# A change to a kernel

A Trainium2 kernel in raw Bass. Each change is traced through the code before it is run; then its result is given, and at the end why.

## The inputs

From the reference program:

~~~python
D_MODEL = 1024
BATCH = 1
SEQ = 1024
DEPTH = 2
DEC_BATCH = 8
DEC_SEQ = 4
PAST_LEN = 2048
PAGE_SIZE = 128
HEAD_DIM = 128
SB_HEADS = 12
BRANCH_WIDTH = 1536
MEM_HEADS = 4
MEM_WIDTH = 512
MIX_WIDTH = 2048
MEM_LEN = 256
POOL_WINDOWS = (2, 4, 8, 16)
POOL_GROUPS = 4
POOL_GROUP_WIDTH = 384
POOL_STATE_LEN = 15
POOL_IN_WIDTH = 4096
SB_IN_WIDTH = 7168
SB_BIAS_INIT = -7.0
Q_BLOCK = 128
RMS_EPS = 1e-6
N_POOL_LAYERS = (DEPTH + 1) // 2
N_SB_LAYERS = DEPTH // 2
kernel_name = "hybrid_pool_stickbreak_memory_decode_step"
_drawn_inputs = setup_inputs
def setup_inputs(seed: int = 0) -> dict:
    key = jax.random.key(seed)
    ks = jax.random.split(key, 21)
    f32 = jnp.float32
    n_pages = PAST_LEN // PAGE_SIZE
    n_used = DEC_BATCH * n_pages
    n_phys = n_used + n_used // 4
    def nrm(k, shape, scale=1.0):
        return jax.random.normal(k, shape, f32) * scale
    page_table = jax.random.permutation(ks[7], n_phys)[:n_used].reshape(DEC_BATCH, n_pages).astype(jnp.int32)
    return {
        "x_prompt": nrm(ks[0], (BATCH, SEQ, D_MODEL)),
        "x_sample": nrm(ks[1], (DEC_BATCH, DEC_SEQ, D_MODEL)),
        "cache_mem_k": nrm(ks[2], (DEPTH, DEC_BATCH, MEM_LEN, MEM_HEADS, HEAD_DIM)),
        "cache_mem_v": nrm(ks[3], (DEPTH, DEC_BATCH, MEM_LEN, MEM_HEADS, HEAD_DIM)),
        "state_pool": nrm(ks[4], (N_POOL_LAYERS, DEC_BATCH, POOL_STATE_LEN, BRANCH_WIDTH)),
        "cache_sb_k": nrm(ks[5], (N_SB_LAYERS, n_phys, PAGE_SIZE, SB_HEADS, HEAD_DIM)),
        "cache_sb_v": nrm(ks[6], (N_SB_LAYERS, n_phys, PAGE_SIZE, SB_HEADS, HEAD_DIM)),
        "page_table": page_table,
        "mem_prompt": nrm(ks[8], (BATCH, MEM_LEN, D_MODEL)),
        "norm_g": 1.0 + nrm(ks[9], (DEPTH, D_MODEL), 0.05),
        "w_in_pool": nrm(ks[10], (N_POOL_LAYERS, D_MODEL, POOL_IN_WIDTH), D_MODEL ** -0.5),
        "w_pool_grp": nrm(ks[11], (N_POOL_LAYERS, POOL_GROUPS, POOL_GROUP_WIDTH, POOL_GROUP_WIDTH), POOL_GROUP_WIDTH ** -0.5),
        "pool_scale": 1.0 + nrm(ks[12], (N_POOL_LAYERS, BRANCH_WIDTH), 0.05),
        "w_in_sb": nrm(ks[13], (N_SB_LAYERS, D_MODEL, SB_IN_WIDTH), D_MODEL ** -0.5),
        "sb_bias": SB_BIAS_INIT + nrm(ks[19], (N_SB_LAYERS, SB_HEADS), 0.3),
        "mem_norm_g": 1.0 + nrm(ks[14], (DEPTH, D_MODEL), 0.05),
        "w_mem_kv": nrm(ks[15], (DEPTH, D_MODEL, 2 * MEM_WIDTH), D_MODEL ** -0.5),
        "mem_q_g": 1.0 + nrm(ks[16], (DEPTH, HEAD_DIM), 0.05),
        "mem_k_g": 1.0 + nrm(ks[17], (DEPTH, HEAD_DIM), 0.05),
        "w_out": nrm(ks[18], (DEPTH, MIX_WIDTH, D_MODEL), MIX_WIDTH ** -0.5),
    }
def setup_inputs(seed=0):
    import zlib
    import numpy as np
    out = dict(_drawn_inputs(seed))
    spreads = {}
    factors = {'cache_sb_k': 3.065, 'pool_scale': 2.769, 'sb_bias': 8.0, 'mem_q_g': 8.0}
    for name, (base, spread) in spreads.items():
        noise = np.random.default_rng([zlib.crc32(name.encode()), seed]).standard_normal(out[name].shape)
        drawn = base * np.exp(spread * noise) if base else spread * noise
        out[name] = __import__('jax').numpy.asarray(drawn.astype(out[name].dtype))
    for name, factor in factors.items():
        out[name] = (out[name] * factor).astype(out[name].dtype)
    return out
~~~

## The kernel

This version passes the check below. Parts that the changes do not touch are left out, as marked.

~~~python
from contextlib import ExitStack
import concourse.bass as bass
from concourse import mybir
F32 = mybir.dt.float32
F32R = mybir.dt.float32r
I32 = mybir.dt.int32
ALU = mybir.AluOpType
ACT = mybir.ActivationFunctionType
AX_X = mybir.AxisListType.X
P = 128
D = 1024
KD = D // P
SEQ = 1024
NB_S, T_S = 8, 4
SAMPLES = NB_S * T_S
T = SEQ + SAMPLES
NT = 3
TT = T // NT
TILES = SEQ // P
# ... lines 20 to 22 left out
MH = 4
MW = MH * HD
MEM = 256
MJ = MEM // P
# ... lines 27 to 41 left out
    def sb(self, name, shape, dt=F32):
        return self.ctx.enter_context(self.nc.sbuf_tensor(self.tag + name, shape, dt, side=self.side))
# ... lines 44 to 56 left out
    pe.matmul(out, stat_hi, mov_lo, start=False, stop=False)
    return pe.matmul(out, stat_lo, mov_hi, start=False, stop=last)
HALF = T // 2
# ... lines 60 to 65 stand in the diff
        self.nc, self.k, self.i, self.src, self.columns, self.n = nc, k, i, src, columns, len(columns)
        self.full, self.lo = [], []
        for n in range(7):
            self.allocate_tokens(n)
        self.w_hi = k.sb("w_hi", [P, RING, K2, P], F32R)
        self.w_full, self.w_lo = self.two_kinds("w_lo", [P, RING, K2, P])
# ... lines 72 to 74 left out
        self.loaded_a, self.combined, self.high, self.rest, self.done, self.copied, self.added = (
            k.sem(n) for n in ("loaded_a", "combined", "high", "rest", "done", "copied", "added"))
        self.t_first, self.t_second, self.t_added, self.t_high, self.t_rest, self.v_second, self.v_added = (
            k.sem(n) for n in ("t_first", "t_second", "t_added", "t_high", "t_rest", "v_second", "v_added"))
# ... lines 79 to 85 stand in the diff
        self.copy_at, self.add_at = {}, {}
        for p, x in self.seq:
            if x in ("P1", "P6") or (p, x) == (0, "P5"):
                self.copy_at[p, x] = 2 * len(self.copy_at)
            if x == "P4":
                self.copy_at[p, x] = 2 * len(self.copy_at)
                self.copy_at[p + 1, "P5"] = 2 * len(self.copy_at)
            if x in ("P2", "P3", "P7"):
                self.add_at[p, x] = 2 * len(self.add_at)
    def two_kinds(self, name, shape):
        full = self.k.sb(f"{name}_full", shape)
        return full, self.nc.alloc_sbuf_tensor_at(f"{self.k.tag}{name}", shape, F32R, offset=self.nc.sbuf_top)
    def allocate_tokens(self, n):
        full, lo = self.two_kinds(f"t_lo{n}", [P, K2, HALF])
        self.full.append(full)
        self.lo.append(lo)
    def raw(self, q, half):
        return self.full[{(0, 0): 0, (1, 0): 1, (1, 1): 2, (0, 1): 3}[q, half]]
# ... lines 104 to 118 stand in the diff
    def bank(self, p, name):
        return self.cbank if name in ("P5", "P3") else self.x[(p + (name == "P2")) % 2]
    def load_b(self, sp, p):
        col = self.columns[p][1]
        if p >= 2:
            sp.wait_ge(self.rest, self.at[p - 2, "P4"] + 1)
        sp.dma_start(self.wb[p % 2], self.src[:, col:col + P].rearrange("(k p) n -> p k n", p=P)
                     ).then_inc(self.loaded_b[p % 2], 16)
    def load_a(self, sp, p):
        col = self.columns[p][0]
        if p:
            sp.wait_ge(self.rest, self.at[p - 1, "P3"] + 1)
        sp.dma_start(self.wa, self.src[:, col:col + P].rearrange("(k p) n -> p k n", p=P)).then_inc(self.loaded_a, 16)
    def loads(self, sp, j):
        if j < len(self.seq):
            p, x = self.seq[j]
            if x == "P3" and p + 1 < self.n:
                self.load_a(sp, p + 1)
            if x == "P4" and p + 2 < self.n:
                self.load_b(sp, p + 2)
    def combine(self, gp, i):
        if i >= len(self.seq):
            return
        p, x = self.seq[i]
        a11, a12, a21, a22 = self.wa[:, 0:K2, :], self.wa[:, K2:KD, :], self.wb[p % 2][:, 0:K2, :], self.wb[p % 2][:, K2:KD, :]
        if x == "P5":
            if i >= RING:
                gp.wait_ge(self.done, 2 * (i - RING) + 2)
            gp.wait_ge(self.loaded_b[p % 2], 16 * (p // 2 + 1))
            gp.tensor_tensor(self.w_full[:, i % RING, :, :], a21, a22, ALU.add).then_inc(self.combined, 1)
        if (p, x) == (0, "P5") or (p and x == "P1"):
            gp.wait_ge(self.combined, 4 * p + 1)
            gp.wait_ge(self.loaded_a, 16 * (p + 1))
            gp.tensor_tensor(a21, a11, a21, ALU.subtract).then_inc(self.combined, 1)
        if x == "P6":
            gp.wait_ge(self.combined, 4 * p + 2)
            gp.wait_ge(self.rest, self.at[p, "P1"] + 1)
            gp.tensor_tensor(a11, a22, a21, ALU.subtract).then_inc(self.combined, 1)
        if x == "P3":
            gp.wait_ge(self.combined, 4 * p + 3)
            gp.wait_ge(self.rest, self.at[p, "P2"] + 1)
            gp.tensor_tensor(a12, a12, a11, ALU.subtract).then_inc(self.combined, 1)
    def source(self, i):
        p, x = self.seq[i]
        if x == "P5":
            return self.w_full[:, i % RING, :, :]
        return {"P1": self.wa[:, 0:K2, :], "P6": self.wa[:, 0:K2, :], "P2": self.wa[:, K2:KD, :], "P3": self.wa[:, K2:KD, :],
                "P7": self.wb[p % 2][:, 0:K2, :], "P4": self.wb[p % 2][:, K2:KD, :]}[x]
    def round(self, act, i):
        if i >= len(self.seq):
            return
        p, x = self.seq[i]
        if i >= RING:
            act.wait_ge(self.done, 2 * (i - RING) + 2)
        if x in ("P1", "P2"):
            act.wait_ge(self.loaded_a, 16 * (p + 1))
        elif x == "P4":
            act.wait_ge(self.loaded_b[p % 2], 16 * (p // 2 + 1))
        else:
            act.wait_ge(self.combined, 4 * p + {"P5": 1, "P6": 3, "P3": 4, "P7": 2}[x])
        act.activation(self.w_hi[:, i % RING, :, :], self.source(i), ACT.Copy).then_inc(self.high, 1)
    def remainder(self, dve, i):
        if i >= len(self.seq):
            return
        dve.wait_ge(self.high, i + 1)
        dve.tensor_tensor(self.w_lo[:, i % RING, :, :], self.source(i), self.w_hi[:, i % RING, :, :].bitcast(F32),
                          ALU.subtract).then_inc(self.rest, 1)
    def token_columns(self, t):
        return slice(max(t * P - HALF, 0), t * P - HALF + (P if t < TILES else SAMPLES))
    def token_first(self, dve, t):
        b11, b12, t1 = (self.full[n][:, :, self.token_columns(t)] for n in (0, 3, 5))
# ... lines 190 to 196 stand in the diff
        eng.wait_ge(second, n)
        eng.tensor_tensor(t4, b21, t2, ALU.subtract).then_inc(added, 1)
    def token_fetch(self, sp, tok, t, cols=slice(0, HALF)):
        sp.dma_start(self.full[t][:, :, cols], tok[t, :, :, cols].rearrange("k p t -> p k t")
                     ).then_inc(self.fetched[7 if (t, cols.start) == (0, SUB) else t], 16)
    def token_high(self, act, t, cols=slice(0, HALF)):
        if self.i:
            act.wait_ge(self.fetched[7 if (t, cols.start) == (0, SUB) else t], 16)
        else:
# ... lines 206 to 231 stand in the diff
        p, x = self.seq[i]
        pe.wait_ge(self.rest, i + 1)
# ... lines 234 to 240 stand in the diff
                pe.wait_ge(self.added, self.add_at[p - 1, "P2"] + n + 1)
            if x == "P2" and p:
                pe.wait_ge(self.copied, self.copy_at[p - 1, "P4"] + n + 1)
            if x in ("P6", "P3", "P7"):
                pe.wait_ge(self.copied, self.copy_at[p, {"P6": "P1", "P3": "P5", "P7": "P6"}[x]] + n + 1)
            if x == "P4":
                pe.wait_ge(self.added, self.add_at[p, "P7"] + n + 1)
            out, cols = self.bank(p, x)[n][:, 0:SUB], slice(n * SUB, (n + 1) * SUB)
            for kk in range(K2):
                w_hi, w_lo = self.w_hi[:, i % RING, kk, :], self.w_lo[:, i % RING, kk, :]
                t_hi, t_lo = self.hi[t][:, kk, cols], self.lo[t][:, kk, cols]
                pe.matmul(out, w_hi, t_hi, start=kk == 0 and x in ("P1", "P2", "P5"), stop=False, skip_group_check=True)
                pe.matmul(out, w_hi, t_lo, start=False, stop=False, skip_group_check=True)
                ins = pe.matmul(out, w_lo, t_hi, start=False, stop=kk == K2 - 1, skip_group_check=True)
            ins.then_inc(self.done, 1)
    def copy(self, act, p, x, target, func):
        for n in range(2):
            act.wait_ge(self.done, 2 * self.at[p, x] + n + 1)
            act.activation(target[:, n * SUB:(n + 1) * SUB], self.bank(p, x)[n][:, 0:SUB], func).then_inc(self.copied, 1)
    def add(self, dve, p, x, target):
        for n in range(2):
            dve.wait_ge(self.done, 2 * self.at[p, x] + n + 1)
            dve.wait_ge(self.copied, self.copy_at[p, {"P2": "P1", "P3": "P6", "P7": "P5"}[x]] + n + 1)
            part = target[:, n * SUB:(n + 1) * SUB]
            dve.tensor_tensor(part, self.bank(p, x)[n][:, 0:SUB], part, ALU.add).then_inc(self.added, 1)
def setup_phase(nc, c, A):
    with ExitStack() as ctx:
# ... lines 268 to 276 left out
        with nc.Block() as block:
# ... lines 278 to 315 left out
            def _(dve):
# ... lines 317 to 321 left out
                for g, w in enumerate(WINDOWS):
# ... lines 323 to 329 left out
def token_parts(t):
    at = t * P
# ... lines 332 to 334 left out
    return [x for x in ((0, at, 0, cut), (1, at + cut - HALF, cut, P - cut)) if x[3]]
def front_phase(nc, c, A, O, S, q, source):
    with ExitStack() as ctx:
# ... lines 338 to 362 left out
        s = {n: k.sem(n) for n in (
            "gl squared mean root inv normed turned hi lo ml msq mmean mroot minv mnormed mturned mkept mkept2 whi wlo thi tlo "
            "freed made ksq kmean kroot kinv kout kturned ktev vout stored").split()}
# ... lines 366 to 368 left out
        tiles = lambda g: slice(2 * g, min(2 * g + 2, N))
        with nc.Block() as block:
            @block.sync
            def _(sp):
# ... lines 373 to 384 left out
                def outputs(i):
# ... lines 386 to 389 left out
                    sp.wait_ge(s["vout"], MJ * (i + 1))
# ... lines 391 to 420 left out
                sp.wait_ge(s["stored"], 2 * 5 * 16)
            @block.gpsimd
            def _(gp):
# ... lines 424 to 434 stand in the diff
                    act.wait_ge(xl[t % NX], 32 * (t // NX + 1))
                    if t:
# ... lines 437 to 443 left out
                def evacuate(t):
# ... lines 445 to 447 left out
                    ins.then_inc(s["hi"], 1)
# ... lines 449 to 487 left out
                def values(i):
                    if i:
                        act.wait_ge(s["stored"], 5 * 16)
                    for j in range(MJ):
                        act.wait_ge(s["made"], 8 * i + 7 + j)
                        act.activation(mv[:, j, :], mb[2 + j][:, :], ACT.Copy).then_inc(s["vout"], 1)
# ... lines 494 to 536 left out
                evacuate(5)
                weights(7)
                key_squares(1)
# ... lines 540 to 563 stand in the diff
                    dve.wait_ge(s["squared"], tiles(g).stop)
                    dve.tensor_scalar(ss[:, 1, tiles(g)], ss[:, 0, tiles(g)], 1.0 / D, EPS, ALU.mult, ALU.add
                                      ).then_inc(s["mean"], 1)
# ... lines 567 to 577 left out
                def evacuate(t):
# ... lines 579 to 581 left out
                    ins.then_inc(s["lo"], 1)
                def first_sum(t):
                    dve.wait_ge(s["hi"], t + 1)
                    dve.wait_ge(s["lo"], t + 1)
# ... lines 586 to 669 left out
                inverse(4)
                evacuate(6)
                normed(8)
# ... lines 673 to 679 stand in the diff
                first_sum(7)
# ... lines 681 to 694 stand in the diff
                def memory_turned(n):
                    if n >= 2:
                        pe.wait_ge(s["mkept2"] if n % 2 else s["mkept"], 1)
# ... lines 698 to 702 left out
                def product(n):
                    i, kind, half = n // 4, n % 4 // 2, n % 2
                    pe.wait_ge(s["wlo"], n + 1)
                    if half == 0 and i:
                        pe.wait_ge(s["vout"] if kind else s["kout"], MJ)
                    for kk in range(KD):
                        if n % 4 == 0:
                            pe.wait_ge(s["tlo"], KD * i + kk + 1)
                        for j in range(MJ):
                            ins = product3(pe, mb[2 * kind + j][:, half * WC:(half + 1) * WC], mT_hi[:, kk, j * P:(j + 1) * P],
                                           mT_lo[:, kk, j * P:(j + 1) * P], w_hi[slot(n)][:, kk, :], w_lo[slot(n)][:, kk, :],
                                           kk == 0, kk == KD - 1)
                            if kk == KD - 1:
                                ins.then_inc(s["made"], 1)
                        if n == 3 and kk < KD - 1:
                            ins.then_inc(s["freed"], 1)
# ... lines 719 to 731 left out
                def turn(t):
                    pe.wait_ge(s["normed"], t + 1)
                    for half, free in enumerate((s["hi"], s["lo"])):
# ... lines 735 to 748 left out
                product(0)
                product(1)
                turn(2)
                product(2)
                turn(3)
                product(3)
                keys_turned(0)
                turn(4)
                product(4)
                turn(5)
                product(5)
                turn(6)
                product(6)
                turn(7)
                product(7)
                keys_turned(1)
# ... lines 765 to 772 stand in the diff
    CT = R // 4
    SIZE = 4 * (MH * T + NB_S * MH * CT + 64 + MH * MEM)
    PAGES = (5, 4)
    def __init__(self, nc, k, c, A, S, i):
        self.nc, self.c, self.A, self.S, self.i = nc, c, A, S, i
        self.at = nc.sbuf_top - self.BELOW[i] - self.SIZE
        self.kl = [k.sem(f"kl{n}") for n in range(self.PAGES[i])]
        self.ql, self.rl, self.padded, self.ol, self.tail = (k.sem(n) for n in ("ql", "rl", "padded", "ol", "tail"))
    def place(self, tag):
        place = lambda name, shape, at: self.nc.alloc_sbuf_tensor_at(f"{tag}{self.i}_{name}", shape, F32,
                                                                     offset=self.at + 4 * MH * MEM + at)
# ... lines 784 to 843 left out
def pool_phase(nc, c, A, O, S, q, memory):
    with ExitStack() as ctx:
# ... lines 846 to 873 left out
        with nc.Block() as block:
            @block.sync
            def _(sp):
# ... lines 877 to 900 left out
                for i, (p, x) in enumerate(q.seq):
                    q.loads(sp, i + AHEAD - 1)
                    if x == "P4" and p < 4:
# ... lines 904 to 906 left out
                        sp.wait_ge(q.added, q.add_at[p, "P7"] + 2)
                        sp.wait_ge(q.copied, q.copy_at[p, "P4"] + 2)
                        for blk in range(2):
                            sp.dma_start(S[f"{kind}0"][h + blk], whole[homes[p][blk]]).then_inc(mst[p], 16)
                    if (p, x) == (4, "P5"):
                        squares.store(sp, S["rs0"])
                    for n in range(1, GROUPS):
                        if (p, x) == (first(n), "P2"):
                            finish_group(n - 1)
                            load_group(n)
                sp.wait_ge(q.rest, len(q.seq))
# ... lines 918 to 922 left out
                sp.wait_ge(q.done, 2 * len(q.seq))
# ... lines 924 to 932 left out
            def _(gp):
                def keep(n, m):
                    p, blk = first(n) + m // 2, m % 2
                    gp.wait_ge(q.added, q.add_at[p, "P7" if blk else "P3"] + 2)
# ... lines 937 to 943 left out
                for j in range(6, AHEAD + 1):
                    q.combine(gp, j)
                for i, (p, x) in enumerate(q.seq):
                    q.combine(gp, i + AHEAD + 1)
                    if (p, x) in ((0, "P4"), (1, "P4")):
                        for blk in range(2):
                            gp.wait_ge(q.added, q.add_at[p, "P7"] + 2)
                            gp.wait_ge(q.copied, q.copy_at[p, "P4"] + 2)
                            squares.square(gp, 2 * p + blk, whole[homes[p][blk]])
                    for n in range(GROUPS):
                        if (p, x) == (first(n), "P7"):
                            keep(n, 0)
                        if (p, x) == (first(n), "P4"):
                            keep(n, 1)
                        if (p, x) == (first(n) + 1, "P7"):
                            keep(n, 2)
                gp.wait_ge(q.done, 2 * len(q.seq))
                memory.pad(gp)
            @block.scalar
            def _(act):
                def begin(p):
# ... lines 965 to 973 left out
                    if p >= first(1) and (p - 4) % 3 == 0:
                        act.wait_ge(s["mready"], 9 * ((p - 4) // 3))
# ... lines 976 to 982 stand in the diff
                    q.round(act, i + AHEAD)
                    kind_a, _, kind_b, _ = POOL_KINDS[p]
                    if x == "P5" and p == 0:
                        begin(0)
                    if x == "P1":
                        q.copy(act, p, x, part(p, 0, 0), ACT.Copy)
                    if x == "P6":
                        q.copy(act, p, x, part(p, 0, 1), ACT.Copy)
                    if (p, x) == (3, "P6"):
                        squares.root(act)
                    if x == "P4":
                        q.copy(act, p, x, part(p, 1, 0), ACT.Silu if p in gates else ACT.Copy)
                        if p in gates:
                            act.wait_ge(q.added, q.add_at[p, "P7"] + 2)
# ... lines 997 to 1001 left out
                    q.tokens_scalar(act, i + 1)
            @block.vector
            def _(dve):
# ... lines 1005 to 1014 left out
                def pool_part(n, m, level):
                    window = WINDOWS[order[n]]
                    if level == 0:
# ... lines 1018 to 1022 left out
                        dve.wait_ge(q.added, q.add_at[p, "P7" if blk else "P3"] + 2)
                        if blk:
                            dve.wait_ge(q.copied, q.copy_at[p, "P4"] + 2)
# ... lines 1026 to 1045 left out
                def mix(n):
# ... lines 1047 to 1051 left out
                    for m in range(GB):
                        for u in range(NT):
                            dve.wait_ge(s["mready"], 9 * n + 3 * m + u + 1)
                            g = order[n]
                            dve.scalar_tensor_tensor(out=gate[:, m, unit(u)], in0=aux[(3 * m + u + 1) % 2][:, 0:TT],
# ... lines 1057 to 1063 stand in the diff
                    for n in range(1, GROUPS):
                        if (p, x) == (first(n), "P1"):
                            mix(n - 1)
                    q.remainder(dve, i + AHEAD)
                    if x == "P2":
                        q.add(dve, p, x, part(p, 0, 0))
                    if x == "P3":
                        q.add(dve, p, x, part(p, 0, 1))
                    if (p, x) in ((3, "P1"), (3, "P3")):
                        (squares.mean if x == "P1" else squares.scale)(dve, aux[1])
                    if x == "P7":
                        q.add(dve, p, x, part(p, 1, 1))
                    q.tokens_vector(dve, i + 1)
                    for n in range(GROUPS):
                        if (p, x) == (first(n), "P6"):
                            history(n)
                        at = i - q.at[first(n), "P4"]
# ... lines 1081 to 1084 left out
            def _(pe):
# ... lines 1086 to 1113 left out
                for i, (p, x) in list(enumerate(q.seq))[2:]:
                    q.product(pe, i)
                    if (p, x) in ((1, "P6"), (2, "P6")):
                        squares.sums(pe, 2 * p - 2, aux[1])
                    if (p, x) in ((1, "P7"), (2, "P7")):
                        squares.sums(pe, 2 * p - 1, aux[1])
                    for n in range(GROUPS):
                        if n and (p, x) == (first(n), "P1"):
                            group(n - 1)
                        if (p, x) == (first(n), "P2"):
                            turn_state(n)
                group(GROUPS - 1)
def memory_attention_phase(nc, c, A, O, S, yT, i, hctx, following, memory):
    hctx.close()
    following.allocate()
    with ExitStack() as ctx:
# ... lines 1130 to 1132 left out
        assert nc.sbuf_top == memory.at
# ... lines 1134 to 1162 left out
        s.update({n: k.sem(n) for n in names})
# ... lines 1164 to 1416 left out
        self.at = self.nc.sbuf_top
    def rounded(self, name, shape, at):
        return self.nc.alloc_sbuf_tensor_at(f"ar{self.i}_{name}", shape, F32R, offset=self.at + at)
class OutAhead:
    def __init__(self, nc, ctx, c, A, S, i, arena):
        self.k, self.c, self.A, self.S, self.i, self.arena = Kit(nc, ctx, f"of{i}_", "right"), c, A, S, i, arena
        self.order = list(range(KM)) if i == 0 else list(range(10)) + [12, 13, 14, 15, 10, 11]
        self.early, self.late = [([(0, 4), (4, 8), (8, 12)], (12, 16)), ([(0, 5), (5, 10), (12, 16)], (10, 12))][i]
# ... lines 1425 to 1448 left out
        for at in range(SPLIT):
# ... lines 1450 to 1454 left out
        for at in range(SPLIT, RAW):
# ... lines 1456 to 1466 left out
    def high(self, act, t):
# ... lines 1468 to 1471 left out
        if SPLIT <= n < SPLIT + len(self.early):
            act.wait_ge(self.yl, 16 * len(self.early))
# ... lines 1474 to 1486 left out
class NormTurned:
    def __init__(self, nc, k, c, A, S, begun):
        self.c, self.A, self.S, self.x1, self.tok = c, A, S, S["x1"], S["tok"]
# ... lines 1490 to 1501 left out
        self.at = {t: n for n, t in enumerate(self.order)}
# ... lines 1503 to 1519 left out
    def store(self, sp, t):
        n, cut, wide = self.at[t], self.cut(t), self.width(t)
        if t <= 4:
            sp.wait_ge(self.hi, n + 1)
            sp.wait_ge(self.lo, n + 1)
            w = cut or wide
            for h in range(2):
                sp.dma_start(self.tok[h, :, :, t * P:t * P + w].rearrange("k p t -> p k t"),
                             self.stage[:, K2 * h:K2 * h + K2, 0:w]).then_inc(self.stored, 16)
# ... lines 1529 to 1572 left out
    def evacuate(self, eng, t, half):
# ... lines 1574 to 1579 left out
        if half:
            eng.tensor_copy(to, of).then_inc(self.lo, 1)
        else:
            eng.activation(to, of, ACT.Copy).then_inc(self.hi, 1)
    def sums(self, dve, t):
# ... lines 1585 to 1589 left out
        dve.wait_ge(self.hi, n + 1)
        dve.wait_ge(self.lo, n + 1)
# ... lines 1592 to 1597 left out
def out_phase(nc, c, A, S, i, source, target, sample_in, sample_out, begun):
    with ExitStack() as ctx:
# ... lines 1600 to 1613 left out
        s = {n: k.sem(n) for n in "yl yhi ylo ready added xsl made sadded stored".split()}
# ... lines 1615 to 1619 left out
        with nc.Block() as block:
            @block.sync
            def _(sp):
# ... lines 1623 to 1645 left out
                for t in range(N):
# ... lines 1647 to 1656 left out
                    sp.wait_ge(s["added"], 2 * t + 2)
# ... lines 1658 to 1674 left out
            def _(act):
# ... lines 1676 to 1688 left out
                for t in range(N):
                    if norm:
                        act.wait_ge(s["added"], 2 * t + 2)
# ... lines 1692 to 1705 left out
            def _(dve):
# ... lines 1707 to 1719 left out
                for t in range(N):
# ... lines 1721 to 1725 left out
                    for half in range(2):
                        dve.wait_ge(s["ready"], 2 * t + half + 1)
                        a = x[:, t % 2, half * 512:(half + 1) * 512]
                        dve.tensor_tensor(a, bank[2 * (t % 2) + half][:, :], a, ALU.add).then_inc(s["added"], 1)
# ... lines 1730 to 1744 left out
            def _(pe):
# ... lines 1746 to 1758 left out
                for t in range(N):
                    if t:
                        pe.wait_ge(s["ylo"], t + 1)
                    else:
                        pe.wait_ge(begun.ylo, len(begun.early))
                    if t >= 2:
                        pe.wait_ge(s["added"], 2 * (t - 1))
                    for at, kk in enumerate(begun.order):
# ... lines 1767 to 1770 left out
                        if t == 0:
                            for early in range(at + 1 if at else 0, min(at + 2, KM)):
                                sample_product(early)
# ... lines 1774 to 1776 left out
                        for half in range(2):
                            n = slice(half * 512, (half + 1) * 512)
# ... lines 1779 to 1785 left out
def in_phase(nc, c, A, O, S, q, memory):
    with ExitStack() as ctx:
# ... lines 1788 to 1800 left out
        turns = [p for p, (kind, h) in enumerate(kinds) if kind in ("k", "v")]
        gates = [p for p, (kind, h) in enumerate(kinds) if kind in ("gate", "mg")]
        stored = lambda p: sum(kinds[o][0] != "v" for o in range(p % 2, p, 2))
        weights_at = lambda i: {0: (4,), 1: (5, 6), 2: (7, 8), 3: (9, 10)}.get(i, (i + AHEAD,))
        place = lambda p, blk, half: stage[:, p % 2, blk, half * HALF:(half + 1) * HALF]
        with nc.Block() as block:
            @block.sync
            def _(sp):
# ... lines 1809 to 1816 left out
                                 ).then_inc(rl[r % 2], 16)
                memory.place("mp")
                q.load_a(sp, 0)
# ... lines 1820 to 1826 stand in the diff
                    q.token_fetch(sp, S["tok"], t)
                for j in range(AHEAD - 1):
                    q.loads(sp, j)
                for i, (p, x) in enumerate(q.seq):
                    q.loads(sp, i + AHEAD - 1)
                    kind, h = kinds[p]
                    if x == "P4":
                        if p in gates:
                            sp.wait_ge(s["gated"], 2 * gates.index(p) + 2)
                        sp.wait_ge(q.added, q.add_at[p, "P7"] + 2)
                        sp.wait_ge(q.copied, q.copy_at[p, "P4"] + 2)
# ... lines 1838 to 1843 left out
                    if x == "P2" and p - 1 in turns:
                        store_rows(2 * turns.index(p - 1) + 1)
                    if (p, x) == (4, "P5"):
                        squares.store(sp, S["rs1"])
                    if (p, x) == (q.n - 1, "P1"):
                        sp.wait_ge(q.rest, len(q.seq))
                        for b in range(3):
                            memory.keys(sp, b)
                    if (p, x) == (q.n - 1, "P6"):
# ... lines 1853 to 1855 left out
                    if (p, x) == (q.n - 1, "P3"):
# ... lines 1857 to 1862 left out
            def _(gp):
                for j in range(AHEAD + 1):
                    q.combine(gp, j)
                for i, (p, x) in enumerate(q.seq):
                    q.combine(gp, i + AHEAD + 1)
                    if (p, x) in ((0, "P4"), (1, "P4")):
                        for blk in range(2):
                            gp.wait_ge(q.added, q.add_at[p, "P7"] + 2)
                            gp.wait_ge(q.copied, q.copy_at[p, "P4"] + 2)
                            squares.square(gp, 2 * p + blk, stage[:, p % 2, blk, :])
                gp.wait_ge(q.done, 2 * q.at[q.n - 1, "P6"] + 2)
                memory.pad(gp)
            @block.scalar
            def _(act):
                def first(p):
# ... lines 1878 to 1882 left out
                            act.wait_ge(s["turned"], 6 * turns.index(p - 2) + 6)
                    q.copy(act, p, "P5", place(p, 1, 1), ACT.Copy)
                q.round(act, 0)
# ... lines 1886 to 1894 stand in the diff
                        q.round(act, j)
                    gate = p in gates
                    if x == "P5" and p == 0:
                        first(0)
                    if x == "P1":
                        q.copy(act, p, x, place(p, 0, 0), ACT.Copy)
                    if (p, x) == (3, "P6"):
                        squares.root(act)
                    if x == "P6":
                        q.copy(act, p, x, place(p, 0, 1), ACT.Copy)
                    if x == "P4":
                        q.copy(act, p, x, place(p, 1, 0), ACT.Silu if gate else ACT.Copy)
                        if gate:
                            act.wait_ge(q.added, q.add_at[p, "P7"] + 2)
# ... lines 1909 to 1912 left out
                    q.tokens_scalar(act, i + 1)
            @block.vector
            def _(dve):
# ... lines 1916 to 1923 left out
                    dve.wait_ge(s["turned"], 3 * r + 3)
                    dve.tensor_copy(new[:, r % 2, :], aux[0][0:SAMPLES, 0:P]).then_inc(s["rowed"], 1)
                q.remainder(dve, 0)
# ... lines 1927 to 1935 stand in the diff
                        q.remainder(dve, j)
                    if x == "P2":
                        q.add(dve, p, x, place(p, 0, 0))
                        if p - 1 in turns:
                            new_out(2 * turns.index(p - 1) + 1)
                    if x == "P3":
                        q.add(dve, p, x, place(p, 0, 1))
                    if (p, x) in ((3, "P1"), (3, "P3")):
                        (squares.mean if x == "P1" else squares.scale)(dve, aux[1])
                    if x == "P7":
                        q.add(dve, p, x, place(p, 1, 1))
                    q.tokens_vector(dve, i + 1)
                    if x == "P5" and p - 1 in turns:
                        rows_out(2 * turns.index(p - 1))
                    if x == "P4" and p in turns:
                        new_out(2 * turns.index(p))
                    if x == "P1" and p - 1 in turns:
                        rows_out(2 * turns.index(p - 1) + 1)
            @block.tensor
            def _(pe):
                def turn_rows(r):
                    p, blk = turns[r // 2], r % 2
                    pe.wait_ge(q.added, q.add_at[p, "P7" if blk else "P3"] + 2)
                    if blk:
                        pe.wait_ge(q.copied, q.copy_at[p, "P4"] + 2)
# ... lines 1961 to 1973 left out
                for i, (p, x) in enumerate(q.seq):
                    q.product(pe, i)
                    if (p, x) in ((1, "P6"), (2, "P6")):
                        squares.sums(pe, 2 * p - 2, aux[1])
                    if (p, x) in ((1, "P7"), (2, "P7")):
                        squares.sums(pe, 2 * p - 1, aux[1])
                    if x == "P5" and p - 1 in turns:
                        turn_rows(2 * turns.index(p - 1))
                    if x == "P4" and p in turns:
                        turn_new(2 * turns.index(p))
                    if x == "P1" and p - 1 in turns:
                        turn_rows(2 * turns.index(p - 1) + 1)
                    if x == "P2" and p - 1 in turns:
# ... lines 1987 to 2004 left out
class StickAhead:
    def __init__(self, nc, ctx, c, A, O, S, arena, out):
        self.arena, self.out = arena, out
        self.k, self.c, self.A, self.O, self.S = Kit(nc, ctx, "bf_", "right"), c, A, O, S
    def allocate(self):
# ... lines 2010 to 2022 left out
        self.paged, self.scored, self.rest, self.queried, self.added = (
            k.sem(n) for n in ("paged", "scored", "rest", "queried", "added"))
# ... lines 2025 to 2034 left out
        at = (u // 8) * PAGES + PG * group(u)[0] + x
# ... lines 2036 to 2039 left out
        i, at = value_page(n)
# ... lines 2041 to 2045 left out
        A, S = self.A, self.S
# ... lines 2047 to 2061 left out
    def fetch_rest(self, sp):
        O, S = self.O, self.S
# ... lines 2064 to 2066 left out
        sp.dma_start(self.kn[:, :, :], S["kT"][:, :, SEQ:T].rearrange("h p t -> p h t")).then_inc(self.added, 16)
        sp.dma_start(self.qn[:, :, :], S["qT"][:, :, SEQ:T].rearrange("h p t -> p h t")).then_inc(self.added, 16)
        sp.dma_start(self.vn[:, :], O["sbv_s"][0].rearrange("b t h d -> (b t) (h d)")).then_inc(self.added, 16)
# ... lines 2070 to 2073 left out
def stick_phase(nc, c, A, O, S, begun):
# ... lines 2075 to 2140 left out
    with ExitStack() as ctx:
# ... lines 2142 to 2174 left out
        vout = k.ps("vout")
# ... lines 2176 to 2190 left out
        with nc.Block() as block:
# ... lines 2192 to 2295 left out
            def _(act):
# ... lines 2297 to 2351 left out
                def values_out(i):
# ... lines 2353 to 2355 left out
                    act.activation(vev[:, :], vout[:, 0:VC], ACT.Copy).then_inc(s["ve"], 1)
# ... lines 2357 to 2388 left out
            def _(dve):
# ... lines 2390 to 2405 left out
                def exponent(t):
                    n = steps[t][4]
                    lo = 512 - n
# ... lines 2409 to 2413 left out
                def output(t):
# ... lines 2415 to 2420 left out
                    cols = slice(ch * 512, (ch + 1) * 512)
                    dve.tensor_tensor(gh[:, h % 2, cols], obank[:, :], gh[:, h % 2, cols], ALU.mult).then_inc(s["oev"], 1)
# ... lines 2423 to 2480 left out
                def new_output():
                    dve.wait_ge(s["nz"], 3)
                    dve.tensor_copy(onew[:, :, :], new(vout)).then_inc(s["nout"], 1)
# ... lines 2484 to 2506 left out
                def sample_output(i):
# ... lines 2508 to 2511 left out
                    cols = slice(i * T_S, (i + 1) * T_S)
                    dve.tensor_tensor(onew[:, :, cols], vout[:, 0:HEADS * T_S].rearrange(
                        "p (h t) -> p h t", h=HEADS), onew[:, :, cols], ALU.add).then_inc(s["so"], 1)
# ... lines 2515 to 2550 left out
            def _(pe):
# ... lines 2552 to 2658 left out
                def new_tokens(m):
                    if m == 0:
                        pe.wait_ge(begun.added, 48)
# ... lines 2662 to 2696 left out
    S = {n: nc.dram_tensor(f"scratch_{n}", shape, F32, kind="Internal").ap() for n, shape in (
        ("yT0", (16, P, T)), ("yT1", (16, P, T)), ("x1", (T, D)), ("qT", (HEADS, P, T)), ("kT", (HEADS, P, T)),
        ("gT", (HEADS, P, T)), ("mkT", (2, P, MH * MEM)), ("mq0", (MH, P, T)), ("mg0", (MH, P, T)), ("mq1", (MH, P, T)),
        ("mg1", (MH, P, T)), ("rs0", (P, QuerySquares.COLUMNS)), ("tok", (7, K2, P, HALF)), ("rs1", (P, QuerySquares.COLUMNS)))}
# ... lines 2701 to 2703 left out
             "before": k.sb("before", [P, P]), "neg": k.sb("neg", [P, P]),
# ... lines 2705 to 2769 left out
~~~

## The check

Each version is built for the chip and then run in the instruction-level simulator with its race detector on. The run must end, and the outputs must be finite and agree with the reference within bounds. A version can fail by a data race, a semaphore race, a deadlock, NaN or inf, wrong values, a read of memory that it has not written, or a refusal by the build. The simulator fills memory that was never written with NaN and refuses most reads of bytes that still belong to an earlier tile.

## Change 1, to the kernel above

~~~diff
--- before.py
+++ after.py
@@ -60,6 +60,7 @@
 SUB = HALF // 2
 K2 = KD // 2
 RING, AHEAD = 8, 7
+EARLY = (0, 1, 5)
 class Quads:
     TOKENS = {"P1": 0, "P2": 1, "P3": 2, "P4": 6, "P5": 5, "P6": 4, "P7": 3}
     def __init__(self, nc, k, c, i, src, columns):
@@ -79,7 +80,7 @@
         self.fetched = [k.sem(f"fetched{n}") for n in range(8)] if i else None
         self.seq = []
         for p in range(self.n):
-            self.seq += [(p, x) for x in ("P1", "P2", "P5", "P6", "P3", "P7")] if p == 0 else (
+            self.seq += [(p, x) for x in ("P1", "P5", "P2", "P6", "P3", "P7")] if p == 0 else (
                 [(p, "P5"), (p - 1, "P4")] + [(p, x) for x in ("P1", "P2", "P6", "P3", "P7")])
         self.seq.append((self.n - 1, "P4"))
         self.at = {x: i for i, x in enumerate(self.seq)}
@@ -104,15 +105,15 @@
     def allocate_early(self):
         size = 4 * K2 * HALF
         self.early = [self.nc.alloc_sbuf_tensor_at(f"{self.k.tag}t_hi{n}", [P, K2, HALF], F32R,
-                                                   offset=self.nc.sbuf_top - size * (n + 1)) for n in range(2)]
-        self.hi = self.early + [None] * 5
+                                                   offset=self.nc.sbuf_top - size * (at + 1)) for at, n in enumerate(EARLY)]
+        self.hi = [dict(zip(EARLY, self.early)).get(n) for n in range(7)]
     def allocate_rest(self):
         if self.i == 0:
-            for n in range(2):
+            for n in EARLY:
                 self.k.sb(f"t_hi{n}_place", [P, K2, HALF], F32R)
-        places = {n: self.k.sb(f"t_hi{n}", [P, K2, HALF], F32R) for n in ((4, 2, 3, 5, 6) if self.i == 0 else (0, 1, 4, 2, 3, 5, 6))}
+        places = {n: self.k.sb(f"t_hi{n}", [P, K2, HALF], F32R) for n in (0, 1, 5, 4, 2, 3, 6) if self.i or n not in EARLY}
         if self.i == 0:
-            places.update(enumerate(self.early))
+            places.update(zip(EARLY, self.early))
         self.hi = [places[n] for n in range(7)]
     def allocate_banks(self, k):
         self.x, self.cbank, self.aux = [k.ps("x", 2), k.ps("y", 2)], k.ps("c", 2), k.ps("aux", 2)
@@ -190,7 +191,7 @@
         dve.tensor_tensor(t1, b12, b11, ALU.subtract).then_inc(self.t_first, 1)
     def token_others(self, eng, t):
         b21, b22, t1, b12, t2, t4 = (self.full[n][:, :, self.token_columns(t)] for n in (1, 2, 5, 3, 4, 6))
-        second, added, n = (self.t_second, self.t_added, t - 3) if t < 7 else (self.v_second, self.v_added, t - 6)
+        second, added, n = (self.t_second, self.t_added, t - 3) if t < TILES else (self.v_second, self.v_added, 1)
         eng.wait_ge(self.t_first, t - 3)
         eng.tensor_tensor(t2, b22, t1, ALU.subtract).then_inc(second, 1)
         eng.tensor_tensor(b12, b22, b12, ALU.subtract).then_inc(added, 1)
@@ -206,26 +207,22 @@
             if t == 5 and cols.start == 0:
                 act.wait_ge(self.t_first, TILES - 3)
             if t == 4:
-                act.wait_ge(self.t_second, 3)
-                act.wait_ge(self.v_second, 2)
+                act.wait_ge(self.t_second, 4)
+                act.wait_ge(self.v_second, 1)
             if t in (2, 3, 6):
-                act.wait_ge(self.t_added, 6)
-                act.wait_ge(self.v_added, 4)
+                act.wait_ge(self.t_added, 8)
+                act.wait_ge(self.v_added, 2)
         act.activation(self.hi[t][:, :, cols], self.full[t][:, :, cols], ACT.Copy).then_inc(self.t_high, 1)
     def token_rest(self, dve, t, n, cols=slice(0, HALF)):
         dve.wait_ge(self.t_high, n)
         dve.tensor_tensor(self.lo[t][:, :, cols], self.full[t][:, :, cols], self.hi[t][:, :, cols].bitcast(F32), ALU.subtract
                           ).then_inc(self.t_rest, 1)
+    def token_halves(self, t):
+        return [(t, slice(n * SUB, (n + 1) * SUB)) for n in range(2)]
     def tokens_scalar(self, act, i):
-        if i == 0:
-            for n in range(2):
-                self.token_high(act, 5, slice(n * SUB, (n + 1) * SUB))
         for t in {1: (4,), 2: (2,), 3: (3,), 4: (6,)}.get(i, ()):
             self.token_high(act, t)
     def tokens_vector(self, dve, i):
-        if i == 0:
-            for n in range(2):
-                self.token_rest(dve, 5, n + 4, slice(n * SUB, (n + 1) * SUB))
         for t, n in {1: ((4, 6),), 2: ((2, 7),), 3: ((3, 8),), 4: ((6, 9),)}.get(i, ()):
             self.token_rest(dve, t, n)
     def product(self, pe, i):
@@ -234,7 +231,7 @@
         t = self.TOKENS[x]
         for n in range(2):
             if p == 0:
-                pe.wait_ge(self.t_rest, {"P1": n + 1, "P2": 3, "P5": n + 4, "P6": 6, "P3": 7, "P7": 8, "P4": 9}[x])
+                pe.wait_ge(self.t_rest, {"P1": n + 1, "P5": n + 3, "P2": 5, "P6": 6, "P3": 7, "P7": 8, "P4": 9}[x])
             if x == "P5" and p:
                 pe.wait_ge(self.added, self.add_at[p - 1, "P3"] + n + 1)
             if x == "P1" and p:
@@ -424,11 +421,10 @@
                 q.token_others(gp, 4)
                 q.token_others(gp, 5)
                 gp.wait_ge(s["made"], 12)
-                for j in range(3):
+                for j in range(6):
                     q.combine(gp, j)
                 q.token_others(gp, 6)
-                for j in range(3, 6):
-                    q.combine(gp, j)
+                q.token_others(gp, 7)
             @block.scalar
             def _(act):
                 def squares(t):
@@ -540,24 +536,25 @@
                 root(4)
                 evacuate(6)
                 act.wait_ge(s["made"], 12)
-                for j in range(2):
+                for j in range(3):
                     q.round(act, j)
                 key_root(1)
                 act.wait_ge(s["wlo"], 8)
                 act.wait_ge(s["hi"], 5)
-                for n in range(2):
-                    q.token_high(act, 0, slice(n * SUB, (n + 1) * SUB))
+                for t, cols in q.token_halves(0):
+                    q.token_high(act, t, cols)
                 evacuate(7)
-                q.round(act, 2)
-                act.wait_ge(s["lo"], 5)
-                q.token_high(act, 1)
+                q.round(act, 3)
                 evacuate(8)
+                for t, cols in q.token_halves(5):
+                    q.token_high(act, t, cols)
                 values(1)
                 keys_turned(1)
-                q.round(act, 3)
                 act.wait_ge(s["made"], 14)
                 for j in range(4, 6):
                     q.round(act, j)
+                act.wait_ge(s["lo"], 5)
+                q.token_high(act, 1)
             @block.vector
             def _(dve):
                 def mean(g):
@@ -673,7 +670,7 @@
                 key_mean(1)
                 first_sum(6)
                 key_inverse(1)
-                for j in range(2):
+                for j in range(3):
                     q.remainder(dve, j)
                 key_normed(1)
                 evacuate(7)
@@ -681,14 +678,13 @@
                 evacuate(8)
                 first_sum(8)
                 dve.wait_ge(q.t_first, TILES - 3)
-                for n in range(2):
-                    q.token_rest(dve, 0, n + 1, slice(n * SUB, (n + 1) * SUB))
-                q.token_others(dve, 7)
+                for n, (t, cols) in enumerate(q.token_halves(0)):
+                    q.token_rest(dve, t, n + 1, cols)
+                q.remainder(dve, 3)
                 q.token_others(dve, 8)
-                dve.wait_ge(q.t_added, 6)
-                dve.wait_ge(q.v_added, 4)
-                q.token_rest(dve, 1, 3)
-                for j in range(2, 6):
+                for n, (t, cols) in enumerate(q.token_halves(5)):
+                    q.token_rest(dve, t, n + 3, cols)
+                for j in range(4, 6):
                     q.remainder(dve, j)
             @block.tensor
             def _(pe):
@@ -765,8 +761,9 @@
                 turn(8)
                 pe.wait_ge(s["hi"], N)
                 pe.wait_ge(s["lo"], N)
-                for j in range(2):
-                    q.product(pe, j)
+                q.product(pe, 0)
+                pe.wait_ge(s["vout"], 2 * MJ)
+                q.product(pe, 1)
 class MemoryAhead:
     BELOW = (KM * SAMPLES * 4 + 4 * KD * KU * 4, KM * SAMPLES * 4 + 4 * KD * KU * 4 + 4 * (4 * BW + 128 + 4 * SEQ))
     R = NB_S * MH * T_S
@@ -976,7 +973,6 @@
                     if p >= first(1) and (p - 4) % 3 == 1:
                         act.wait_ge(s["ystored"], 16 * GB * ((p - 4) // 3))
                     q.copy(act, p, "P5", part(p, 1, 1), ACT.Copy)
-                q.tokens_scalar(act, 0)
                 for j in range(6, AHEAD):
                     q.round(act, j)
                 for i, (p, x) in enumerate(q.seq):
@@ -1057,7 +1053,9 @@
                                                      scalar=c["vec"][:, 32 + GB * g + m:33 + GB * g + m],
                                                      in1=gate[:, m, unit(u)], op0=ALU.mult, op1=ALU.mult
                                                      ).then_inc(s["mixed"], 1)
-                q.tokens_vector(dve, 0)
+                dve.wait_ge(q.t_added, 8)
+                dve.wait_ge(q.v_added, 2)
+                q.token_rest(dve, 1, 5)
                 for j in range(6, AHEAD):
                     q.remainder(dve, j)
                 for i, (p, x) in enumerate(q.seq):
@@ -1820,7 +1818,7 @@
                 for n in range(2):
                     q.token_fetch(sp, S["tok"], 0, slice(n * SUB, (n + 1) * SUB))
                 q.load_b(sp, 0)
-                for t in (1, 5):
+                for t in (5, 1):
                     q.token_fetch(sp, S["tok"], t)
                 q.load_b(sp, 1)
                 for t in (4, 2, 3, 6):
@@ -1886,9 +1884,10 @@
                 for n in range(2):
                     q.token_high(act, 0, slice(n * SUB, (n + 1) * SUB))
                 q.round(act, 1)
+                for t, cols in q.token_halves(5):
+                    q.token_high(act, t, cols)
+                q.round(act, 2)
                 q.token_high(act, 1)
-                q.round(act, 2)
-                q.tokens_scalar(act, 0)
                 q.round(act, 3)
                 for i, (p, x) in enumerate(q.seq):
                     for j in weights_at(i):
@@ -1927,9 +1926,10 @@
                 for n in range(2):
                     q.token_rest(dve, 0, n + 1, slice(n * SUB, (n + 1) * SUB))
                 q.remainder(dve, 1)
-                q.token_rest(dve, 1, 3)
+                for n, (t, cols) in enumerate(q.token_halves(5)):
+                    q.token_rest(dve, t, n + 3, cols)
                 q.remainder(dve, 2)
-                q.tokens_vector(dve, 0)
+                q.token_rest(dve, 1, 5)
                 q.remainder(dve, 3)
                 for i, (p, x) in enumerate(q.seq):
                     for j in weights_at(i):
~~~

### Trace

1. The diff, in order.
 - `EARLY = (0, 1, 5)` is new.
 - Trip 0 of `seq` becomes P1, P5, P2, P6, P3, P7.
 - `allocate_early`/`allocate_rest` give high tiles 0, 1 and 5 early places.
 - `token_others`: tiles 4 to 7 count on `t_second`/`t_added`, tile 8 on `v_*`.
 - `token_high`: thresholds become 4/1 and 8/2.
 - `token_halves` is new, and the i == 0 branches of `tokens_scalar`/`tokens_vector` go.
 - `product`: new `t_rest` thresholds.
 - Front GpSimd: six combines, then `token_others` 6 and 7.
 - Front ScalarE and VectorE: tokens reordered, token 5 brought in, token 1's remainder taken out.
 - Front TensorE: P1, a wait on `vout`, then P5.
 - Pool phase: `tokens_scalar(act, 0)` goes; VectorE gets two waits and token 1's remainder.
 - In phase: the fetches and the three token steps are reordered.

2. `seq`. New positions are P1=0, P5=1, P2=2, P6=3, P3=4, P7=5. `combine(1)` adds a21+a22 into `w_full` slot 1 (`combined` 1), then a21 = a11-a21 (2). `combine(3)` waits `combined` 2 and `rest` 1. `combine(4)` waits `combined` 3 and `rest >= at[0, "P2"] + 1` = 3. `copy_at` and `add_at` are rebuilt from `seq`, and P1 still precedes P6 and P2 precedes P3. `wait_ge(self.added/copied, ...)` at p=0 uses P5 copied before P3 (the `begin(0)` on x == "P5"). ScalarE then meets P1, P5 in that order, and `copy_at` numbers them in the same order: 0 and 2. The indices agree.

3. Could the six combines deadlock? GpSimd passes `made` 12, then `combine(1)`. `combine(3)` needs `remainder(0)`; `combine(4)` needs `remainder(2)`. ScalarE rounds 0, 1, 2 need `loaded_a` and `combined` 1. VectorE's `for j in range(3): q.remainder` follows `first_sum(6)`. `round(3)` needs `combined` 3, which needs only `rest` 1. No later instruction on those queues is needed by an earlier one, judged on printed lines. The load lines are left out. No cycle appears.

4. TensorE order in the front phase. The second product, now P5, writes `cbank` instead of `x[1]`. Before it stands `pe.wait_ge(s["vout"], 2 * MJ)` = 4. `values(1)` raises `vout` to 4 after `made` 15 and 16, which PE issues earlier, so no hang follows. The front bank placement is left out; the added wait covers the value banks' readers.

5. Token semaphores. ScalarE raises `t_high`: token 0 halves 1, 2; token 5 halves 3, 4; token 1 gives 5. VectorE waits n+1 = 1, 2; n+3 = 3, 4; then 5 in the pool phase. `product` waits P1: 1, 2; P5: 3, 4; P2: 5; P6: 6. The in phase does the same, with `fetched` semaphores per token. All numbers agree.

6. `token_others` counts. GpSimd runs t = 4, 5, 6, 7 with n = 1, 2, 3, 4, giving `t_second` 4 and `t_added` 8. VectorE runs t = 8 with n = 1, giving `v_second` 1 and `v_added` 2. The thresholds 4/1 and 8/2 are exactly the totals, so token 4 (t2) and tokens 2, 3, 6 are rounded only after all five tiles.

7. Which buffer does each remainder overwrite? `two_kinds` makes `full` with `sb` and then `lo` at `offset=self.nc.sbuf_top`. The early places at `sbuf_top - size * (at + 1)`, later reserved by `sb`, show the stack growing downwards, so `sbuf_top` after `sb` is the start of `full`. Thus `lo[n]` is the same bytes as `full[n]`, and `token_rest(t)` destroys `full[t]` in place. Every reader of `full[t]` must be finished before it.

8. Token 0: `full[0]` is b11, read by `token_first`. `dve.wait_ge(q.t_first, TILES - 3)` = 5 precedes the remainder. Closed.

9. Token 1: `full[1]` is b21, read by `t4 = b21 - t2`. The remainder now stands in the pool phase behind `q.t_added` 8 and `q.v_added` 2, all ten additions. Closed.

10. Token 5: `full[5]` is t1, written by `token_first` and read by `eng.tensor_tensor(t2, b22, t1, ALU.subtract).then_inc(second, 1)` for each of t = 4..8. Its remainder used to run in the pool phase through `q.tokens_vector(dve, 0)`, after VectorE had passed `t_added` 6 and `v_added` 4 in the front phase. It now runs in the front phase as `q.token_rest(dve, t, n + 3, cols)` straight after `q.token_others(dve, 8)`. Is there still a wait for GpSimd's tiles 6 and 7?

11. The chain into that write: `token_rest` waits `t_high` 3 or 4. ScalarE raises these in `token_high(5, ...)`, whose only dependency of its own is `t_first` 5: `if t == 5 and cols.start == 0`. `t_first` counts the writes of t1, not its reads. The `t_second` wait is under `if t == 4`, and the `t_added` wait under `if t in (2, 3, 6)`. VectorE's `token_others(8)` waits `t_first` 5 and its own `v_second`. Neither names GpSimd's tiles.

12. Could `remainder(3)` before it order GpSimd indirectly? It waits `high` 4, raised by `round(3)`, which waits `combined` 3, raised by `combine(3)`. GpSimd's order is `combine(0..5)`, then `token_others(6)`, then `token_others(7)`. `combine(3)` lies before both, so its completion says nothing of them. `round(0..2)` and `remainder(0..2)` reach back no later than `combine(1)`.

13. The bytes: `token_columns(6)` is 768-528 = 240 to 368, and `token_columns(7)` is 368 to 496. The first half of the remainder writes columns 0 to 264, overlapping tile 6 in 240 to 264. The second writes 264 to 528, overlapping tile 6 in 264 to 368 and all of tile 7. GpSimd reads these through `full[5]`, on all 128 partitions, while VectorE may already have replaced t1 with its remainder. The Trainium skill, on the architecture, says engines run in parallel and are ordered only by semaphores. GpSimd also waits for nothing that VectorE does after its remainder, so neither direction is ordered.

14. ScalarE's `token_high(5)` only reads t1, as GpSimd does, so that pair is harmless. High tile 5 goes to the third early place, 8448 bytes per partition further down; what the front phase keeps there is left out. `t_first` 5 puts that write after `first_sum(8)`, hence after all nine `hi` and `lo` evacuations, as far as the printed lines go.

15. Weighing: the numbers, the order of P5 and P2, and the queues hold. The fault met first is the in-place remainder of token 5 on VectorE, unordered against GpSimd's reads of t1 in tiles 6 and 7; the missing order holds on every schedule. Wrong t2 and t4 values could follow, but only if VectorE gets there first. The forecast is a data race report in SBUF.

Verdict before the run: it fails with a data race (chance of passing: 6 in 100).

### Result

The version failed with a data race.

~~~text
RaceCondition: Single-core race (core 0)
WRITE(h0_t_lo5_131) without proper synchronization with prior op READ(h0_t_lo5_full) which is Pool instruction #26, but this WRITE is only synchronized with Pool instructions through #24.
Prior Instruction I-218 :  PL TensorTensor wait:S[h0_t_first]>=3 out=[dt.float32@h0_t_lo4_full_set+240:[[2112, 128], [528, 4], [1, 128]]] in=[dt.float32@h0_t_lo2_full_set+240:[[2112, 128], [528, 4], [1, 128]], dt.float32@h0_t_lo5_full_set+240:[[2112, 128], [528, 4], [1, 128]]] op=AluOpType.subtract  update:S[h0_t_second]++1
Current Instruction I-601 : DVE TensorTensor wait:S[h0_t_high]>=3 out=[dt.float32r@h0_t_lo5_131_set:[[2112, 128], [528, 4], [1, 264]]] in=[dt.float32@h0_t_lo5_full_set:[[2112, 128], [528, 4], [1, 264]], dt.float32@h0_t_hi5_136_set:[[2112, 128], [528, 4], [1, 264]]] op=AluOpType.subtract  update:S[h0_t_rest]++1
~~~

## Trying a fix

Steps 10 to 13 found it: I-601 is VectorE's first-half remainder, waiting `t_high` 3; I-218 is GpSimd's tile 6 read at column 240, Pool instruction #26, ordered only through #24. The repair can wait for all four `t_second` increments, which follow those reads of t1.

~~~diff
--- before.py
+++ after.py
@@ -683,4 +683,5 @@
                 q.remainder(dve, 3)
                 q.token_others(dve, 8)
+                dve.wait_ge(q.t_second, 4)
                 for n, (t, cols) in enumerate(q.token_halves(5)):
                     q.token_rest(dve, t, n + 3, cols)
~~~

`t_second` 4 comes with GpSimd's last read of t1, so both halves are covered; VectorE's own tile 8 is covered by `v_second`. No cycle shows: GpSimd needs `rest` 3 and `t_first` 4, both supplied earlier on VectorE. The in phase fetches its tokens and has no such readers. What remains is a second fault in left-out lines, such as P5's bank or the third early place; a pass is more likely. Chance of passing: 83 in 100.

The patched version passed the check.

The run confirms that `dve.wait_ge(q.t_second, 4)` orders GpSimd's t1 reads and that no second fault shows in the simulator; the patched version was not run on a chip. The patch cures the fault and keeps the change. It waits for more than the first half needs: columns 0 to 264 reach no tile past tile 6, so by the printed code a wait for 3 before that half and for 4 before the second would do.

## Why change 1 failed

The Trainium skill's architecture page supplies the rule: only semaphores order engines. `t_first` counts writes of t1, while `t_second` counts GpSimd's subtractions that read it. In the passing kernel the remainder ran in `q.tokens_vector(dve, 0)`, after VectorE had passed `t_added` 6 and `v_added` 4. A chip would be exposed too, whenever VectorE arrives first (not run).

The trace in hindsight. Steps 10 to 13 decided it: the moved remainder, the waits that do not cover GpSimd's reads, and the overlap in columns 240 to 264.

The in-place aliasing of step 7, inferred from `sbuf_top`, is confirmed by the reported pair. The pass of the patched version also supports steps 3 to 6 in the simulator: queues, banks and counts. Steps 3, 4 and 14 leaned partly on left-out lines (loads, bank placement, what lies under the third early place) and said so. Which wrong values would follow is not run.

To carry over. When an in-place overwrite is moved earlier, list every engine that reads the old contents and check that the waits at the new place, directly or through other waits, order the overwrite after those reads, not merely after the writes that produced the old contents.
